# A change to a kernel

A Trainium2 kernel in Tile. Each change is traced through the code before it is run; then its result is given, and at the end why.

## The inputs

From the reference program:

~~~python
D_MODEL = 1024
BATCH = 1
SEQ = 1024
DEPTH = 2
N_A_LAYERS = DEPTH // 2
N_B_LAYERS = DEPTH - N_A_LAYERS
CONV_WIDTH = 31
N_HEADS = 16
HEAD_DIM = D_MODEL // N_HEADS
D_FF = 4 * D_MODEL
D_PLE = 256
Q_BLOCK = 128
EPS = 1e-6
NEG_BIG = -1e30
kernel_name = "yoco_conformer_fox_hybrid"
_drawn_inputs = setup_inputs
def setup_inputs(seed: int = 0) -> dict:
    key = jax.random.key(seed)
    ks = jax.random.split(key, 32)
    f32 = jnp.float32
    nrm = lambda k, shape, scale: (jax.random.normal(k, shape, f32) * scale)
    gain = lambda k, shape: 1.0 + 0.05 * jax.random.normal(k, shape, f32)
    D = D_MODEL
    x = jax.random.normal(ks[0], (BATCH, SEQ, D), f32)
    p = jax.random.normal(ks[1], (DEPTH, BATCH, SEQ, D_PLE), f32)
    mix_norm = gain(ks[2], (DEPTH, D))
    conv_w_pw1 = nrm(ks[3], (N_A_LAYERS, D, 2 * D), D ** -0.5)
    conv_b_pw1 = nrm(ks[4], (N_A_LAYERS, 2 * D), 0.02)
    conv_w_dw = nrm(ks[5], (N_A_LAYERS, CONV_WIDTH, D), CONV_WIDTH ** -0.5)
    conv_b_dw = nrm(ks[6], (N_A_LAYERS, D), 0.02)
    conv_ln_g = gain(ks[7], (N_A_LAYERS, D))
    conv_ln_b = nrm(ks[8], (N_A_LAYERS, D), 0.02)
    conv_w_pw2 = nrm(ks[9], (N_A_LAYERS, D, D), 0.5 * D ** -0.5)
    conv_b_pw2 = nrm(ks[10], (N_A_LAYERS, D), 0.02)
    kv_norm = gain(ks[11], (D,))
    w_kvf = jnp.concatenate([
        nrm(ks[12], (D, 2 * D), D ** -0.5),
        nrm(ks[13], (D, N_HEADS), 0.1 * D ** -0.5),
    ], axis=1)
    b_f = jax.random.uniform(ks[14], (N_HEADS,), f32, 1.0, 6.0)
    attn_w_q = nrm(ks[15], (N_B_LAYERS, D, D), D ** -0.5)
    attn_w_o = nrm(ks[16], (N_B_LAYERS, D, D), 0.5 * D ** -0.5)
    ffn_norm = gain(ks[17], (DEPTH, D))
    ffn_w1 = nrm(ks[18], (DEPTH, D, D_FF), D ** -0.5)
    ffn_w2 = nrm(ks[19], (DEPTH, D_FF, D), 0.5 * D_FF ** -0.5)
    ple_norm = gain(ks[20], (DEPTH, D))
    ple_w_gate = nrm(ks[21], (DEPTH, D, D), D ** -0.5)
    ple_w_proj = nrm(ks[22], (DEPTH, D_PLE, D), 0.5 * D_PLE ** -0.5)
    final_norm = gain(ks[23], (D,))
    return {"x": x, "p": p, "mix_norm": mix_norm,
            "conv_w_pw1": conv_w_pw1, "conv_b_pw1": conv_b_pw1,
            "conv_w_dw": conv_w_dw, "conv_b_dw": conv_b_dw,
            "conv_ln_g": conv_ln_g, "conv_ln_b": conv_ln_b,
            "conv_w_pw2": conv_w_pw2, "conv_b_pw2": conv_b_pw2,
            "kv_norm": kv_norm, "w_kvf": w_kvf, "b_f": b_f,
            "attn_w_q": attn_w_q, "attn_w_o": attn_w_o,
            "ffn_norm": ffn_norm, "ffn_w1": ffn_w1, "ffn_w2": ffn_w2,
            "ple_norm": ple_norm, "ple_w_gate": ple_w_gate, "ple_w_proj": ple_w_proj,
            "final_norm": final_norm}
def setup_inputs(seed=0):
    import zlib
    import numpy as np
    out = dict(_drawn_inputs(seed))
    spreads = {}
    factors = {'mix_norm': 3.218,
     'conv_b_pw1': 7.937,
     'conv_b_dw': 4.478,
     'conv_ln_g': 3.157,
     'conv_ln_b': 8.0,
     'conv_b_pw2': 2.761,
     'kv_norm': 6.634,
     'ple_norm': 8.0}
    for name, (base, spread) in spreads.items():
        noise = np.random.default_rng([zlib.crc32(name.encode()), seed]).standard_normal(out[name].shape)
        drawn = base * np.exp(spread * noise) if base else spread * noise
        out[name] = __import__('jax').numpy.asarray(drawn.astype(out[name].dtype))
    for name, factor in factors.items():
        out[name] = (out[name] * factor).astype(out[name].dtype)
    return out
~~~

## The kernel

This version passes the check below. Parts that the changes do not touch are left out, as marked.

~~~python
import itertools
from contextlib import ExitStack
import numpy as np
import concourse.bass as bass
import concourse.tile as tile
from concourse import mybir
from concourse.masks import make_identity
F32 = mybir.dt.float32
F32R = mybir.dt.float32r
BF16 = mybir.dt.bfloat16
AF = mybir.ActivationFunctionType
ALU = mybir.AluOpType
PSUM = bass.MemoryType.PSUM
DRAM = bass.MemoryType.DRAM
P = 128
D = 1024
T = 1024
KT = D // P
HB = 512
NH = T // HB
FF = 4096
NCH = FF // D
NHEAD = 16
HD = 64
CW = 31
PAD = CW - 1
KP = 2
EPS = 1e-6
NEG = -1e30
VEC = {}
# ... lines 31 to 38 left out
NVEC = _off
ONPOOL = (6,)
KSPLIT = 5
LAG = 2
SPLIT0 = 4
URGENT = 4000
class K:
    def __init__(self, ctx, tc, a):
        self.ctx, self.tc, self.nc, self.a = ctx, tc, tc.nc, a
        nc = self.nc
        self.cp = ctx.enter_context(tc.tile_pool(name="cp", bufs=1))
        self.tp = ctx.enter_context(tc.tile_pool(name="tp", bufs=4))
        self.big = ctx.enter_context(tc.tile_pool(name="big", bufs=8))
        self.dr = ctx.enter_context(tc.tile_pool(name="dr", bufs=1, space=DRAM))
        self.vec = self.cp.tile([P, NVEC], F32, name="vec")
        nc.sync.dma_start(self.vec, a["vec"])
        self.ident = self.cp.tile([P, P], F32, name="ident")
        make_identity(nc, self.ident)
        self.ones = self.cp.tile([P, P], F32, name="ones")
        nc.vector.memset(self.ones, 1.0)
        self.meanm = self.cp.tile([P, P], F32, name="meanm")
        nc.vector.memset(self.meanm, 1.0 / D)
        self.mhalf = self.cp.tile([P, 4], F32, name="mhalf")
        nc.vector.memset(self.mhalf, -0.5)
        nc.scalar.activation(self.cp.tile([P, 1], F32, name="tbl"), self.mhalf[:, 0:1], AF.Sigmoid)
    def v(self, name, k=0):
        o, n = VEC[name]
        return self.vec[:, o + k : o + k + 1]
    def pool(self, ctx, name, bufs, space=None):
        kw = {} if space is None else {"space": space}
        return ctx.enter_context(self.tc.tile_pool(name=name, bufs=bufs, reuse_waits="tile", **kw))
    def work_pools(self, ctx, n, raw=2, t=4):
        self.wp, self.raws = self.pool(ctx, f"wp{n}", 3), raw
        self.tt = self.pool(ctx, f"tt{n}", t)
    def slot(self, shape, dt, name):
        return self.big.tile(shape, dt, name=name, tag="big")
    def tmp(self, name, dt=F32, cols=HB):
        return self.tt.tile([P, cols], dt, name=name, tag="t")
    def psum_pools(self, ctx, n, mm=6):
        self.mmp = self.pool(ctx, f"mmp{n}", mm, PSUM)
        self.stp, self.stt = self.pool(ctx, f"stp{n}", 2, PSUM), "st"
    def mm(self, name, cols=HB):
        return self.mmp.tile([P, cols], F32, name=name, tag="mm")
    def split(self, src, h, l, copy=None, sub=None):
        copy = copy or self.nc.scalar.copy
        sub = sub or self.nc.vector
        copy(h, src)
        sub.tensor_tensor(l, src, h.bitcast(F32), ALU.subtract)
    def panel(self, src, kt, name, gain=None, k0=0, width=P, sub=None, pool=None, tag=None):
        nc = self.nc
        if pool is None:
            raw = self.wp.tile([P, kt * width], F32, name=f"raw_{name}", tag="raw", bufs=self.raws)
        else:
            raw = pool.tile([P, kt * width], F32, name=f"raw_{name}", tag=tag)
        nc.sync.dma_start(raw, src)
        if gain is not None:
            r3 = raw.rearrange("p (k m) -> p k m", m=width)
            o, n = VEC[gain]
            g = self.vec[:, o + k0 : o + k0 + kt].unsqueeze(2).to_broadcast([P, kt, width])
            nc.gpsimd.tensor_tensor(r3, r3, g, ALU.mult)
        wh = self.wp.tile([P, kt * width], F32R, name=f"wh_{name}", tag="wh")
        wl = self.wp.tile([P, kt * width], F32R, name=f"wl_{name}", tag="wl")
        self.split(raw, wh, wl, sub=sub)
        r = lambda t: t.rearrange("p (k m) -> p k m", m=width)
        return r(wh), r(wl)
    def mm3(self, ps, w, x, kt, k0=0, start=True, stop=True):
        wh, wl = w
        xh, xl = x
        for k in range(k0, kt):
            for n, (p, q) in enumerate(((wh, xh), (wh, xl), (wl, xh))):
                self.nc.tensor.matmul(
                    ps, p[:, k, :], q[:, k, :],
                    start=(start and k == k0 and n == 0), stop=(stop and k == kt - 1 and n == 2),
                )
    def linear(self, src, n, x, evac, name, kt=KT, sub=None, halves=(0, 1)):
        for j in range(n):
            w = self.panel(src[j], kt, f"{name}{j}", sub=sub)
            for h in halves:
                ps = self.mm(f"ps_{name}{j}_{h}")
                self.mm3(ps, w, x[h], kt)
                evac(j, h, ps)
    def bcast(self, col, name):
        nc = self.nc
        with self.tc.high_priority(offset=URGENT):
            bc = self.stp.tile([P, HB], F32, name=f"bc_{name}", tag=self.stt)
            for b in range(4):
                nc.tensor.matmul(
                    bc[:, b * P : (b + 1) * P], col[:, b : b + 1].to_broadcast([P, P]), self.ident,
                    start=True, stop=True,
                )
        return bc
    def stile(self, name):
        if self.sqp is None:
            return self.tmp(name)
        bufs = 3 if self.sqt == "pt" else 2
        return self.sqp.tile([P, HB], F32, name=name, tag=self.sqt, bufs=bufs)
    def squares(self, xs, name):
        def sq(k):
            t = self.stile(f"sq_{name}_{k}")
            self.nc.scalar.activation(t, xs(k), AF.Square)
            return t
        return sq
    def rstd(self, xs, name, late=0, ahead=URGENT):
        nc = self.nc
        sq = self.squares(xs, name)
        ps = self.stp.tile([P, HB], F32, name=f"st_{name}", tag=self.stt)
        def reduce(x, first, last):
            with self.tc.high_priority(offset=ahead):
                for b in range(4):
                    nc.tensor.matmul(
                        ps[:, b : b + 1], x[:, b * P : (b + 1) * P], self.meanm[:, 0:1],
                        start=first and b == 0, stop=last and b == 3,
                    )
        acc = self.tmp(f"acc_{name}")
        nc.scalar.activation(acc, xs(0), AF.Square)
        for k in range(1, KT - late):
            nc.vector.tensor_tensor(acc, acc, sq(k), ALU.add)
        reduce(acc, True, late == 0)
        if late:
            reduce(sq(KT - 1), False, True)
        with self.tc.high_priority(offset=URGENT):
            ms = self.tp.tile([P, 4], F32, name=f"ms_{name}", tag="ms", bufs=4)
            nc.vector.tensor_scalar(ms, ps[:, 0:4], EPS, None, ALU.add)
            r = self.tp.tile([P, 4], F32, name=f"r_{name}", tag="r", bufs=4)
            nc.gpsimd.tensor_tensor(r, ms, self.mhalf, ALU.pow)
        return r, self.bcast(r, name)
    def stats(self, hT, h, name, ahead=URGENT):
        r, ps = self.rstd(lambda k: hT[h][:, k, :], f"{name}{h}", ahead=ahead)
        bc = self.tp.tile([P, HB], F32, name=f"bs_{name}{h}", tag="bc", bufs=2)
        self.nc.scalar.copy(bc, ps)
        return r, bc
    def xpair(self, name, h, pool=None):
        pool = pool or self.big
        return tuple(
            pool.tile([P, KT, HB], F32R, name=f"{name}{q}{h}", tag="big") for q in "hl"
        )
    def operand(self, hT, h, gain, name, pool=None):
        nc = self.nc
        xh, xl = self.xpair(name, h, pool)
        for k in range(KT):
            src = hT[h][:, k, :]
            if gain is None:
                self.split(src, xh[:, k, :], xl[:, k, :])
            else:
                g = self.v(gain, k)
                nc.scalar.activation(xh[:, k, :], src, AF.Copy, scale=g)
                nc.vector.scalar_tensor_tensor(
                    xl[:, k, :], src, g, xh[:, k, :].bitcast(F32), ALU.mult, ALU.subtract
                )
        return xh, xl
    def normed(self, hT, gain, name, halves=(0, 1), pools=(None, None)):
        x = {h: self.operand(hT, h, gain, f"{name}x", pools[h]) for h in halves}
        s = {h: self.stats(hT, h, name) for h in halves}
        return x, s
    def load_x(self):
        hT = []
        src = self.a["xT"].rearrange("p (h k t) -> p h k t", h=NH, k=KT)
        for h in range(NH):
            t = self.slot([P, KT, HB], F32, f"hT{h}")
            for q in range(4):
                s = slice(q * 2, q * 2 + 2)
                self.nc.scalar.dma_start(t[:, s, :], src[:, h, s, :])
            hT.append(t)
        return hT
    def ple_proj(self, l, ahead):
        nc = self.nc
        out = self.dr.tile([KT, P, T], F32, name=f"proj{l}")
        pt = self.slot([P, 2, KP, T], F32R, f"pT{l}")
        for k in range(KP):
            with self.tc.high_priority(offset=ahead()):
                raw = self.wp.tile([P, T], F32, name=f"raw_p{l}{k}", tag="raw", bufs=self.raws)
                nc.sync.dma_start(raw, self.a["pT"][l, :, k * T : (k + 1) * T])
                self.split(raw, pt[:, 0, k, :], pt[:, 1, k, :])
        for j in range(KT):
            if j % 4 == 0:
                with self.tc.high_priority(offset=ahead()):
                    w4 = self.panel(self.a["wproj"][l, j // 4], KP, f"pj{l}{j}", width=4 * P)
            w = [t[:, :, j % 4 * P : (j % 4 + 1) * P] for t in w4]
            for h in range(NH):
                s = slice(h * HB, (h + 1) * HB)
                with self.tc.high_priority(offset=ahead()):
                    ps = self.mm(f"ps_pj{l}{j}{h}")
                    self.mm3(ps, w, (pt[:, 0, :, s], pt[:, 1, :, s]), KP)
                    t = self.tmp(f"pj{l}{j}{h}") if h else self.cv.tile([P, HB], F32, name=f"pj{l}{j}{h}", tag="pj", bufs=2)
                    nc.scalar.copy(t, ps)
                    nc.sync.dma_start(out[j, :, s], t)
        return out
    def glu(self, hT, u, cs, halves, x, s):
        nc, a = self.nc, self.a
        for c in cs:
# ... lines 229 to 256 left out
    def taps(self, u, h, onpool=()):
        nc = self.nc
        y = self.slot([P, KT, HB], F32, f"y{h}")
        for c in range(KT):
# ... lines 261 to 263 left out
            if c in onpool:
                for j in range(CW):
                    m = self.cv.tile([P, HB], F32, name=f"cm{c}{j}{h}", tag="sq", bufs=2) if j else yc
# ... lines 267 to 270 left out
            acc = [self.yp.tile([P, HB], F32, name=f"ya{i}{c}{h}", tag=f"ya{i}") for i in (0, 1)]
            for j in range(CW):
# ... lines 273 to 276 left out
                else:
                    nc.vector.tensor_scalar(
                        o, s(j), w(j), None if j else b, ALU.mult, *(() if j else (ALU.add,))
                    )
            nc.vector.tensor_tensor(yc, yc, acc[1], ALU.add)
        return y
    def ln_silu(self, y, h):
        nc = self.nc
        yk = lambda k: y[:, k, :]
        acc = self.tmp(f"acc_m{h}")
        nc.vector.tensor_tensor(acc, yk(0), yk(1), ALU.add)
        for k in range(2, KT):
            nc.vector.tensor_tensor(acc, acc, yk(k), ALU.add)
        bm = self.stp.tile([P, HB], F32, name=f"cs_m{h}", tag=self.stt)
        with self.tc.high_priority(offset=URGENT):
            nc.tensor.matmul(bm, self.meanm, acc, start=True, stop=True)
        for k in range(KT):
            nc.vector.tensor_tensor(yk(k), yk(k), bm, ALU.subtract)
        r, br = self.rstd(yk, f"ln{h}")
        for k in range(KT):
            nc.vector.scalar_tensor_tensor(yk(k), yk(k), self.v("ln_g", k), br, ALU.mult, ALU.mult)
            sg = self.stile(f"lsg{h}{k}")
            b = self.v("ln_b", k)
            nc.scalar.activation(sg, yk(k), AF.Sigmoid, bias=b)
            nc.vector.scalar_tensor_tensor(yk(k), yk(k), b, sg, ALU.add, ALU.mult)
        xh, xl = self.xpair("x1", h)
        for k in range(KT):
            self.split(yk(k), xh[:, k, :], xl[:, k, :], sub=self.subs[h] if k else None)
        return xh, xl
    def pw2(self, hT, x1, h):
        nc = self.nc
        def evac(j, h, ps):
            nc.vector.scalar_tensor_tensor(
                hT[h][:, j, :], ps, self.v("b_pw2", j), hT[h][:, j, :], ALU.add, ALU.add
            )
        self.linear(self.a["wpw2"], KT, {h: x1}, evac, f"pw2{h}", halves=(h,), sub=self.subs[h])
    def ffn(self, hT, l, halves=(0, 1), sub=None, pools=(None, None)):
        nc = self.nc
        a = self.a
        tag = f"{l}{halves[0]}"
        x, s = self.normed(hT, f"ffn{l}", f"f{tag}", halves, pools)
        for c in range(NCH):
            r = {h: self.xpair(f"r{l}{c}", h) for h in halves}
            def evac1(j, h, ps):
                t = self.tmp(f"fa{l}{c}{j}{h}")
                nc.vector.scalar_tensor_tensor(t, ps, 0.0, s[h][1], ALU.max, ALU.mult)
                rh, rl = r[h][0][:, j, :], r[h][1][:, j, :]
                nc.scalar.activation(t, t, AF.Square)
                self.split(t, rh, rl)
            def evac2(j, h, ps):
                nc.vector.tensor_tensor(hT[h][:, j, :], ps, hT[h][:, j, :], ALU.add)
            kw = dict(sub=sub, halves=halves)
            self.linear(a["wf1"][l, c * KT : (c + 1) * KT], KT, x, evac1, f"fa{tag}{c}", **kw)
            self.linear(a["wf2"][l, c], KT, r, evac2, f"fb{tag}{c}", **kw)
    def ple(self, hT, l, proj, pools=(None, None), apart=False):
        nc = self.nc
        x, s = self.normed(hT, f"ple{l}", f"g{l}", pools=pools)
        def evac(j, h, ps):
            pj = self.tmp(f"lpj{l}{j}{h}")
            nc.sync.dma_start(pj, proj[j, :, h * HB : (h + 1) * HB])
            sg = self.tmp(f"gs{l}{j}{h}")
            nc.vector.tensor_tensor(sg, ps, s[h][1], ALU.mult)
            nc.scalar.activation(sg, sg, AF.Sigmoid)
            nc.vector.tensor_tensor(sg, sg, pj, ALU.mult)
            nc.vector.tensor_tensor(hT[h][:, j, :], hT[h][:, j, :], sg, ALU.add)
        for hs in ((0,), (1,)) if apart else ((0, 1),):
            self.linear(self.a["wgate"][l], KT, x, evac, f"gt{l}{hs[0]}", halves=hs)
    def final(self, hT):
        nc = self.nc
        out = self.a["out"].rearrange("p (h k t) -> p h k t", h=NH, k=KT)
        for h in range(NH):
            r, bc = self.rstd(lambda k: hT[h][:, k, :], f"fin{h}", late=h)
            for k in range(KT):
                nc.vector.scalar_tensor_tensor(
                    hT[h][:, k, :], hT[h][:, k, :], self.v("fin", k), bc, ALU.mult, ALU.mult
                )
                if k % 2:
                    nc.sync.dma_start(out[:, h, k - 1 : k + 1, :], hT[h][:, k - 1 : k + 1, :])
    def first(self, hT):
        nc, tc = self.nc, self.tc
        self.subs = (nc.gpsimd, None)
        with ExitStack() as c1:
            self.work_pools(c1, 0)
            self.psum_pools(c1, 0, 4)
            with ExitStack() as c:
                self.cv = self.pool(c, "cv", 1)
                self.yp = self.pool(c, "yp", 1, PSUM)
                self.sqp = None
                self.wdw = self.cv.tile([P, KT, CW], F32, name="wdw")
                nc.sync.dma_start(self.wdw, self.a["wdw"].rearrange("p (k j) -> p k j", j=CW))
                u = []
                for i in range(KT):
                    t = self.cv.tile([P, PAD + T], F32, name=f"u{i}")
                    nc.vector.memset(t[:, 0:PAD], 0.0)
                    u.append(t)
                x, s = {}, {}
                self.glu(hT, u, range(KT), (0, 1), x, s)
                p0 = tc.cur_priority
                yA = self.taps(u, 0, ONPOOL)
                ahead = lambda: max(tc.cur_priority - p0 + 100, 1)
                pj0, pj1 = self.ple_proj(0, ahead), self.ple_proj(1, ahead)
                self.sqp, self.sqt = self.cv, "sq"
                with tc.high_priority(offset=1):
                    x1 = self.ln_silu(yA, 0)
                p0 = tc.cur_priority
                yB = self.taps(u, 1)
                back = tc.cur_priority - p0
            self.sqp = None
            with tc.high_priority(offset=back + 3000):
                self.pw2(hT, x1, 0)
                self.ffn(hT, 0, (0,), sub=nc.gpsimd)
            self.sqp, self.sqt = self.tp, "bc"
            x1 = self.ln_silu(yB, 1)
            self.pw2(hT, x1, 1)
            self.sqt, self.sqp = "sq", self.pool(c1, "sq0", 3)
            self.ffn(hT, 0, (1,))
            self.ple(hT, 0, pj0)
        return pj1
    def attention(self, hT):
        nc, tc, a = self.nc, self.tc, self.a
        hd = self.dr.tile([NH, P, KT * HB], F32, name="hd")
        for h in range(NH):
            nc.sync.dma_start(hd[h], hT[h].rearrange("p k t -> p (k t)"))
        cd = self.dr.tile([NHEAD, T], F32, name="cd")
        od = self.dr.tile([KT, P, T], F32, name="od")
        with ExitStack() as c2:
# ... lines 403 to 410 left out
            mask = self.cp.tile([P, P], F32, name="mask")
# ... lines 412 to 417 left out
            self.qls = [self.at.tile([P, 2, T], F32R, name=f"ql{i}", tag=f"ql{i}", bufs=1) for i in range(2)]
# ... lines 419 to 421 left out
            self.tri = self.cp.tile([P, P], F32, name="tri")
# ... lines 423 to 426 left out
            self.bfr = self.cp.tile([P, NHEAD], F32, name="bfr")
            nc.sync.dma_start(self.bfr, a["bf"].partition_broadcast(P))
            self.zf = self.cp.tile([P, KT, NHEAD], F32, name="zf")
            self.x, self.s = self.normed(hT, None, "at")
            NP = NHEAD // 2
# ... lines 432 to 436 left out
            for _ in self.project_qk(0, cur):
                pass
            late, o, self.steps = [], {}, []
            self.xo, self.hn = None, []
            fills, tail = [], 0
            units = [(p, e, u) for p in range(NP) for u in ((0, 1, 2, 3) if p == NP - 1 else (3, 2, 1, 0)) for e in range(2)]
            for i, (p, e, u) in enumerate(units):
                if i % 8 == 0:
                    for it in fills:
                        for _ in it:
                            pass
                    fills = []
                    if p % 2 == 0 and p + 2 < NP:
                        fills.append(self.project_v(p // 2 + 1, cur))
                    if p + 1 < NP:
                        fills.append(self.project_qk(p + 1, cur))
                    if p == NP - 2:
                        self.load_h(hd, 0)
                    if p == NP - 1:
                        self.load_h(hd, 1)
                    fills = [itertools.chain(*fills)]
                    cur[p, "cb"] = self.gate_rows(p, cd)
                late.append((self.scores(cur, p, e, u), cur, p, e, u))
                if len(late) > 1:
                    self.values(*late.pop(0), o, od)
                next(fills[0], None)
                if i >= 8 * (NP - 2) + 3 and tail < KSPLIT:
                    self.load_o(od, tail)
                    tail += 1
            while late:
                self.values(*late.pop(0), o, od)
            self.flush(0)
            for h in range(NH):
                for _ in self.out_product(0, KSPLIT, (h,), self.at):
                    pass
                if h == 0:
                    for p in range(KSPLIT, NP - 1):
                        self.load_o(od, p)
        c3 = ExitStack()
        self.work_pools(c3, 2)
        self.psum_pools(c3, 2)
        self.big2 = self.pool(c3, "big2", 2)
        self.sqt, self.sqp = "sq", self.pool(c3, "sq2", 3)
        for _ in self.out_product(KSPLIT, NP):
            pass
        return self.hn, c3
    def load_h(self, hd, h):
        t = self.slot([P, KT, HB], F32, f"hTb{h}")
        self.nc.sync.dma_start(t.rearrange("p k t -> p (k t)"), hd[h])
        self.hn.append(t)
    def load_o(self, od, p):
        if self.xo is None:
            self.xo = [self.xpair("xo", h) for h in range(NH)]
        raw = self.wp.tile([P, T], F32, name=f"raw_o{p}", tag="raw", bufs=self.raws)
        self.nc.sync.dma_start(raw, od[p])
        for h in range(NH):
            x = self.xo[h]
            self.split(raw[:, h * HB : (h + 1) * HB], x[0][:, p, :], x[1][:, p, :])
    def out_product(self, k0, k1, halves=(0, 1), pool=None):
        hn, xo = self.hn, self.xo
        for j in range(KT):
            w = self.panel(self.a["wo"][j][:, k0 * P : k1 * P], k1 - k0, f"wo{k0}{j}{halves[0]}", pool=pool, tag="cb")
            for h in halves:
                ps = self.mm(f"ps_wo{k0}{j}{h}")
                self.mm3(ps, w, [x[:, k0:k1, :] for x in xo[h]], k1 - k0)
                self.nc.vector.tensor_tensor(hn[h][:, j, :], ps, hn[h][:, j, :], ALU.add)
            yield
    def gates(self, cd):
        nc = self.nc
        g = self.at.tile([P, T - P], F32, name="gate0", tag="pr0")
        gr = self.at.tile([P, T], F32, name="gate1", tag="pr1")
        u, e, lt, x = (g[:, i * P : (i + 1) * P] for i in range(4))
        z = self.zf.rearrange("p b n -> p (b n)")
        nc.vector.tensor_scalar(u, z, -1.0, None, ALU.mult)
        nc.vector.tensor_tensor(u, u, z, ALU.min)
        nc.scalar.activation(e, u, AF.Exp)
        nc.vector.tensor_scalar(u, e, 1.0, None, ALU.add)
        nc.scalar.activation(lt, u, AF.Ln)
        nc.vector.tensor_scalar(z, z, 0.0, None, ALU.min)
# ... lines 516 to 520 left out
        N = NHEAD
# ... lines 522 to 525 left out
        st = self.stp.tile([P, HB], F32, name="st_c", tag=self.stt)
        nc.tensor.matmul(st[:, 0:P], self.tri, z, start=True, stop=False)
        nc.tensor.matmul(st[:, N:P], self.ones, x[:, N:P], start=False, stop=True)
        ctok = self.cp.tile([P, KT, N], F32, name="ctok")
        nc.vector.tensor_copy(ctok.rearrange("p b n -> p (b n)"), st[:, 0:P])
        rows = gr[0:N, :]
        for h in range(NH):
            st = self.stp.tile([P, HB], F32, name=f"st_r{h}", tag=self.stt)
# ... lines 534 to 538 left out
    def gate_rows(self, p, cd):
        out = []
        for e in range(2):
            n = 2 * p + e
            cb = self.at.tile([P, T], F32, name=f"cb{n}", tag="cb")
            self.nc.sync.dma_start(cb, cd[n : n + 1, :].partition_broadcast(P))
            out.append(cb)
        return out
    def project_v(self, g, dst):
        nc, a, x, s = self.nc, self.a, self.x, self.s
        W, src, kp = (4 * HD + NHEAD, a["wv0"], 3) if g == 0 else (4 * HD, a["wv"][g - 1], 4)
# ... lines 550 to 553 left out
        V = self.slot([P, KT, 4, P], F32R, f"V{g}")
        dst[f"V{g}"] = V
        for j in range(KT):
# ... lines 557 to 575 left out
            if j % 2:
                yield
    def project_qk(self, p, dst):
        nc, a, x, s = self.nc, self.a, self.x, self.s
        lo, hi = slice(0, HD), slice(HD, P)
        qk = self.slot([P, 4, T], F32R, f"qk{p}")
        ql = self.qls[p % 2]
        dst[p] = (qk, ql)
# ... lines 584 to 608 left out
    def scores(self, cur, p, e, u):
# ... lines 610 to 613 left out
        pr = [self.at.tile([P, T - (1 - b) * P], F32, name=f"pr{n}{u}{b}", tag=f"pr{b}") for b in range(2)]
        for b in range(2):
            i = 2 * u + b
            W = (i + 1) * P
# ... lines 618 to 621 left out
            sm = self.tp.tile([P, 8], F32, name=f"sm{n}{i}", tag="sm", bufs=6)
            m = 0
            for lo in range(0, W, HB):
                hi = min(lo + HB, W)
                cols = max(hi - lo, 256)
                ps = self.sp.tile([P, HB], F32, name=f"s{n}{i}{lo}", tag="s")
# ... lines 628 to 643 left out
    def values(self, pr, cur, p, e, u, o, od):
        nc = self.nc
        n = 2 * p + e
        V = cur[f"V{p // 2}"]
        r, r2 = slice(e * HD, (e + 1) * HD), slice((1 - e) * HD, (2 - e) * HD)
        po = None
        def product(jp, pt):
            nonlocal po
            if jp == 0:
                po = self.pop.tile([P, 256], F32, name=f"po{n}{u}", tag="po")
            for jj in range(2):
                j = 2 * jp + jj
                c = (1 - jj) * 256
                for q in range(2):
                    nc.tensor.matmul(
                        po, V[:, j, n % 4, :], pt[:, q, c : c + 256],
                        start=(j == 0 and q == 0), stop=(jp == u and jj == 1 and q == 1),
                    )
            if jp < u:
                return
            if e == 0:
                o[p, u] = self.tmp(f"o{p}{u}", cols=256)
            ot = o[p, u]
            t = self.tmp(f"po{n}{u}", cols=256)
            nc.scalar.copy(t[r], po[r2])
            nc.vector.tensor_tensor(ot[r], po[r], t[r], ALU.add)
            if e == 1:
                if p < NHEAD // 2 - 1:
                    nc.sync.dma_start(od[p, :, u * 256 : (u + 1) * 256], ot)
                else:
                    h, c = u // 2, slice((u % 2) * 256, (u % 2 + 1) * 256)
                    self.split(ot, self.xo[h][0][:, p, c], self.xo[h][1][:, p, c])
        for jp in range(u + 1):
            ps = self.trp.tile([P, HB], F32, name=f"t{n}{u}{jp}", tag="t")
            pt = self.at.tile([P, 2, HB], F32R, name=f"pt{n}{u}{jp}", tag="pt", bufs=3)
            f = P if jp == u else 0
            for jj in range(2):
                for b in range(2):
                    if jp == u and jj > b:
                        continue
                    c = (1 - jj) * 256 + b * P
                    j = 2 * jp + jj
                    nc.tensor.transpose(ps[:, c : c + P], pr[b][:, j * P : (j + 1) * P], self.ident)
            if f:
                nc.gpsimd.memset(pt[:, :, 0:P].bitcast(F32), 0.0)
            self.split(ps[:, f:HB], pt[:, 0, f:HB], pt[:, 1, f:HB])
            self.steps.append((product, jp, pt))
            self.flush(LAG)
    def flush(self, lag):
        while len(self.steps) > lag:
            f, jp, pt = self.steps.pop(0)
            f(jp, pt)
def build(tc, a):
    with ExitStack() as ctx:
        k = K(ctx, tc, a)
        with ExitStack() as c:
            k.psum_pools(c, 9)
            hT = k.load_x()
        pj1 = k.first(hT)
        hT, c = k.attention(hT)
        with c:
            pools = (None, k.big2)
            k.ffn(hT, 1, pools=pools)
            k.ple(hT, 1, pj1, pools=pools, apart=True)
            k.final(hT)
def _panels(w, width=P):
    kk, m = w.shape
    return np.ascontiguousarray(
        w.reshape(kk // P, P, m // width, width).transpose(2, 1, 0, 3)
    ).reshape(m // width, P, kk // P * width)
def _halves(x):
    return np.ascontiguousarray(
        x.T.reshape(KT, P, NH, HB).transpose(1, 2, 0, 3)
    ).reshape(P, NH * KT * HB)
def prep(inputs):
    i = {n: np.asarray(v) for n, v in inputs.items()}
    col = lambda v: v.reshape(-1, P).T
    wkvf = i["w_kvf"]
    vec = np.concatenate(
        [col(i["mix_norm"][0]), col(i["mix_norm"][1]), col(i["conv_b_pw1"][0]), col(i["conv_b_dw"][0]),
         col(i["conv_ln_g"][0]), col(i["conv_ln_b"][0]), col(i["conv_b_pw2"][0]), col(i["kv_norm"]),
         col(i["ffn_norm"][0]), col(i["ffn_norm"][1]), col(i["ple_norm"][0]), col(i["ple_norm"][1]),
         col(i["final_norm"])], axis=1)
    return {
        "xT": _halves(i["x"][0]),
        "vec": np.ascontiguousarray(vec),
        "wdw": np.ascontiguousarray(i["conv_w_dw"][0].T.reshape(KT, P, CW).transpose(1, 0, 2)).reshape(P, KT * CW),
        "pT": np.stack([
            np.ascontiguousarray(i["p"][l, 0].T.reshape(KP, P, T).transpose(1, 0, 2)).reshape(P, KP * T)
            for l in range(2)]),
        "wproj": np.stack([_panels(i["ple_w_proj"][l], 4 * P) for l in range(2)]),
        "wgate": np.stack([_panels(i["ple_w_gate"][l]) for l in range(2)]),
        "wpw1": _panels(i["conv_w_pw1"][0]),
        "wpw2": _panels(i["conv_w_pw2"][0]),
        "wf1": np.stack([_panels(i["ffn_w1"][l]) for l in range(2)]),
        "wf2": np.stack([
            np.stack([_panels(i["ffn_w2"][l, c * D : (c + 1) * D]) for c in range(NCH)]) for l in range(2)]),
        "wq": _panels(i["attn_w_q"][0]),
        "wk": _panels(np.ascontiguousarray(wkvf[:, :D])),
        "wv0": _panels(np.concatenate([wkvf[:, D : D + 4 * HD], wkvf[:, 2 * D :]], axis=1), 4 * HD + NHEAD)[0],
        "wv": _panels(np.ascontiguousarray(wkvf[:, D + 4 * HD : 2 * D]), 4 * HD),
        "bf": i["b_f"].reshape(1, NHEAD),
        "wo": _panels(i["attn_w_o"][0]),
    }
def unpack(o):
    return np.ascontiguousarray(
        o.reshape(P, NH, KT, HB).transpose(1, 3, 2, 0)
    ).reshape(1, T, D)
def kernel(**inputs):
    import concourse.bacc as _bacc
    from concourse.bass_utils import run_bass_kernel_spmd as _run
    nc = _bacc.Bacc(
        "TRN2", target_bir_lowering=False, num_devices=1, dynamic_dma_scratch_size=1024
    )
    arrays = prep(inputs)
    aps = {
        n: nc.dram_tensor(f"in_{n}", v.shape, mybir.dt.from_np(v.dtype), kind="ExternalInput").ap()
        for n, v in arrays.items()
    }
    aps["out"] = nc.dram_tensor("out", (P, NH * KT * HB), F32, kind="ExternalOutput").ap()
    with tile.TileContext(nc, schedule_with_timeline_sim=True) as tc:
        build(tc, aps)
    r = _run(nc, [{f"in_{n}": v for n, v in arrays.items()}], core_ids=[0])
    return unpack(r.results[0]["out"])
~~~

## The check

Each version is built for the chip and then run in the instruction-level simulator with its race detector on. The run must end, and the outputs must be finite and agree with the reference within bounds. A version can fail by a data race, a semaphore race, a deadlock, NaN or inf, wrong values, a read of memory that it has not written, or a refusal by the build. The simulator fills memory that was never written with NaN and refuses most reads of bytes that still belong to an earlier tile. Tile gives a tile its slot at its first write; tiles of one tag take their slots in the order in which the code first writes them, while other ready work may be reordered; a deadlock over slots is found when the kernel is built.

## Change 1, to the kernel above

~~~diff
--- before.py
+++ after.py
@@ -101,7 +101,7 @@
         self.split(raw, wh, wl, sub=sub)
         r = lambda t: t.rearrange("p (k m) -> p k m", m=width)
         return r(wh), r(wl)
-    def mm3(self, ps, w, x, kt, k0=0, start=True, stop=True):
+    def mm3(self, ps, w, x, kt, k0=0, start=True, stop=True, more=False):
         wh, wl = w
         xh, xl = x
         for k in range(k0, kt):
@@ -109,6 +109,7 @@
                 self.nc.tensor.matmul(
                     ps, p[:, k, :], q[:, k, :],
                     start=(start and k == k0 and n == 0), stop=(stop and k == kt - 1 and n == 2),
+                    skip_group_check=more,
                 )
     def linear(self, src, n, x, evac, name, kt=KT, sub=None, halves=(0, 1)):
         for j in range(n):
@@ -186,8 +187,8 @@
                     xl[:, k, :], src, g, xh[:, k, :].bitcast(F32), ALU.mult, ALU.subtract
                 )
         return xh, xl
-    def normed(self, hT, gain, name, halves=(0, 1), pools=(None, None)):
-        x = {h: self.operand(hT, h, gain, f"{name}x", pools[h]) for h in halves}
+    def normed(self, hT, gain, name, halves=(0, 1)):
+        x = {h: self.operand(hT, h, gain, f"{name}x") for h in halves}
         s = {h: self.stats(hT, h, name) for h in halves}
         return x, s
     def load_x(self):
@@ -310,11 +311,11 @@
                 hT[h][:, j, :], ps, self.v("b_pw2", j), hT[h][:, j, :], ALU.add, ALU.add
             )
         self.linear(self.a["wpw2"], KT, {h: x1}, evac, f"pw2{h}", halves=(h,), sub=self.subs[h])
-    def ffn(self, hT, l, halves=(0, 1), sub=None, pools=(None, None)):
+    def ffn(self, hT, l, halves=(0, 1), sub=None):
         nc = self.nc
         a = self.a
         tag = f"{l}{halves[0]}"
-        x, s = self.normed(hT, f"ffn{l}", f"f{tag}", halves, pools)
+        x, s = self.normed(hT, f"ffn{l}", f"f{tag}", halves)
         for c in range(NCH):
             r = {h: self.xpair(f"r{l}{c}", h) for h in halves}
             def evac1(j, h, ps):
@@ -328,9 +329,216 @@
             kw = dict(sub=sub, halves=halves)
             self.linear(a["wf1"][l, c * KT : (c + 1) * KT], KT, x, evac1, f"fa{tag}{c}", **kw)
             self.linear(a["wf2"][l, c], KT, r, evac2, f"fb{tag}{c}", **kw)
-    def ple(self, hT, l, proj, pools=(None, None), apart=False):
-        nc = self.nc
-        x, s = self.normed(hT, f"ple{l}", f"g{l}", pools=pools)
+    def weight(self, A, t, p, name, pool, sub):
+        nc = self.nc
+        src = {1: A[0], 2: A[1], 4: A[3], 7: A[2]}.get(p, t)
+        if p == 5:
+            nc.vector.tensor_tensor(t, A[2], A[3], ALU.add)
+        elif p == 6:
+            nc.vector.tensor_tensor(t, t, A[0], ALU.subtract)
+        elif p == 3:
+            nc.vector.tensor_tensor(t, A[1], t, ALU.subtract)
+        elif p == 7:
+            nc.vector.tensor_tensor(A[2], A[0], A[2], ALU.subtract)
+        w = pool.tile([P, 2, 2, HB], F32R, name=f"w{name}", tag="w", bufs=3)
+        self.split(src, w[:, 0], w[:, 1], sub=sub)
+        r = lambda v: v.rearrange("p (k m) -> p k m", m=P)
+        return [(r(w[:, 0, n, :]), r(w[:, 1, n, :])) for n in range(2)]
+    def norm4(self, dst, src, gain, k0, bc):
+        for k in range(4):
+            self.nc.vector.scalar_tensor_tensor(
+                dst[:, k], src[:, k0 + k, :], self.v(gain, k0 + k), bc, ALU.mult, ALU.mult
+            )
+    def parts(self, src, xh, xl, sub=None):
+        for q in range(2):
+            s = slice(2 * q, 2 * q + 2)
+            self.split(src[:, s], xh[:, s], xl[:, s], sub=sub)
+        return xh, xl
+    def diff(self, d, a, b):
+        for q in range(2):
+            s = slice(2 * q, 2 * q + 2)
+            self.nc.vector.tensor_tensor(d[:, s], a[:, s], b[:, s], ALU.subtract)
+    def block(self, name):
+        return self.slot([P, 2, 4, HB], F32R, name)
+    def tokens_first(self, hT, gain, name):
+        hd = self.dr.tile([NH, P, KT * HB], F32, name=f"hd_{name}")
+        self.nc.sync.dma_start(hd[0], hT[0].rearrange("p k t -> p (k t)"))
+        bc = self.stats(hT, 0, name)[1]
+        f = self.slot([P, 2, 4, HB], F32, f"z0{name}")
+        x = {}
+        for p, i in ((1, 0), (2, 1)):
+            self.norm4(f[:, i], hT[0], gain, 4 * i, bc)
+            t = self.block(f"x{name}{p}")
+            x[p] = self.parts(f[:, i], t[:, 0], t[:, 1])
+        return hT, x, f, hd, gain, name
+    def tokens_rest(self, hT, x, f, hd, gain, name):
+        nc = self.nc
+        nc.sync.dma_start(hd[1], hT[1].rearrange("p k t -> p (k t)"))
+        xd = self.dr.tile([P, 2, 4, HB], F32, name=f"xd_{name}")
+        bc = self.stats(hT, 1, name)[1]
+        g = self.slot([P, 2, 4, HB], F32, f"z1{name}")
+        def new(p, src):
+            t = self.block(f"x{name}{p}")
+            x[p] = self.parts(src, t[:, 0], t[:, 1])
+        def later():
+            nc.sync.dma_start(xd[:, 0], x[2][0].bitcast(F32))
+            nc.sync.dma_start(xd[:, 1], x[2][1].bitcast(F32))
+            self.norm4(g[:, 1], hT[1], gain, 4, bc)
+            self.diff(f[:, 0], g[:, 1], f[:, 0])
+            new(6, f[:, 0])
+            new(3, g[:, 1])
+            self.diff(g[:, 0], g[:, 1], g[:, 0])
+            self.diff(f[:, 1], f[:, 1], f[:, 0])
+            new(7, g[:, 0])
+            new(4, f[:, 1])
+            t = self.block(f"x{name}2b")
+            nc.sync.dma_start(t.bitcast(F32), xd)
+            x[2] = (t[:, 0], t[:, 1])
+        self.norm4(g[:, 0], hT[1], gain, 0, bc)
+        self.diff(f[:, 0], g[:, 0], f[:, 0])
+        new(5, f[:, 0])
+        return later
+    def seven(self, w, x, n, k4, name, done, order=(1, 2, 5, 6, 3, 7, 4), between=None):
+        bank = {}
+        for p in order:
+            first = p in (1, 5, 2)
+            chain = {1: 0, 6: 0, 7: 0, 4: 0, 5: 1, 3: 1, 2: 2}[p]
+            xp = x(p)
+            for i in range(n):
+                if first:
+                    bank[chain, i] = self.mm(f"ps{name}_{chain}{p}{i}")
+                ps = bank[chain, i]
+                self.mm3(ps, w(p, i), xp, k4, start=first, more=not first)
+                done(p, i, ps)
+            if between:
+                between(p)
+    def ffn_both(self, l, first):
+        nc, a = self.nc, self.a
+        rd = self.dr.tile([8, 16, P, HB], F32, name=f"rd{l}")
+        with ExitStack() as c:
+            self.mmp = self.stp = self.pool(c, f"mmf{l}", 8, PSUM)
+            self.stt = "mm"
+            self.sqp = None
+            sp = self.pool(c, f"sw{l}", 2)
+            wr = self.pool(c, f"wr{l}", 4)
+            hT, x, _, hd, gain, name = first
+            with ExitStack() as c1:
+                self.tt = self.pool(c1, f"ev{l}", 16)
+                raw = {}
+                def load(g):
+                    if g % 2:
+                        t = self.slot([P, 4, 2, HB], F32, f"rwa{l}{g}")
+                        raw[g] = [t[:, b] for b in range(4)]
+                    else:
+                        raw[g] = [wr.tile([P, 2, HB], F32, name=f"rwa{l}{g}{b}", tag="wr") for b in range(4)]
+                    for b in range(4):
+                        m, q = b // 2, b % 2
+                        nc.sync.dma_start(
+                            raw[g][b],
+                            a["wf1"][l, 2 * g + 16 * m : 2 * g + 16 * m + 2, :, q * HB : (q + 1) * HB]
+                            .rearrange("n p f -> p n f"),
+                        )
+                load(0)
+                load(1)
+                rest = []
+                def between(p):
+                    if p == 1:
+                        rest.append(self.tokens_rest(*first))
+                    elif p == 2:
+                        rest[0]()
+                self.ffn_in(l, (0, 1), raw, sp, x, rd, between)
+                for g in range(2, 8):
+                    load(g)
+                    self.ffn_in(l, (g,), raw, sp, x, rd)
+            with ExitStack() as c2:
+                wq = self.pool(c2, f"wq{l}", 8)
+                hT = []
+                def load_h():
+                    h = len(hT)
+                    t = self.slot([P, KT, HB], F32, f"hTc{l}{h}")
+                    nc.sync.dma_start(t.rearrange("p k t -> p (k t)"), hd[h])
+                    hT.append(t)
+                for c in range(4):
+                    self.ffn_out(l, c, hT, load_h, wr, wq, sp, rd)
+        return hT
+    def ffn_in(self, l, gs, raw, sp, x, rd, between=None):
+        nc = self.nc
+        t = {g: sp.tile([P, 2, HB], F32, name=f"wt{l}{g}", tag="t") for g in gs}
+        ws, c = {}, [{} for _ in range(2 * len(gs))]
+        def w(p, i):
+            g = gs[i // 2]
+            if i % 2 == 0:
+                sub = nc.vector if p in ((1, 2) if between else (5, 6, 7)) else nc.gpsimd
+                ws[p, g] = self.weight(raw[g], t[g], p, f"a{l}{g}{p}", sp, sub)
+            return ws[p, g][i % 2]
+        def done(p, i, ps):
+            d, k = c[i], 2 * gs[0] + i
+            tt = lambda q: self.tmp(f"e{l}{k}{q}")
+            ve = nc.vector.tensor_tensor
+            def keep(q, t):
+                nc.sync.dma_start(rd[q, k], t)
+            def add(o):
+                ve(o, ps, o, ALU.add)
+                nc.vector.scalar_tensor_tensor(o, o, 0.0, o, ALU.max, ALU.mult)
+                return o
+            if p in (1, 5, 6):
+                o = d[p] = tt(p)
+                nc.scalar.copy(o, ps)
+            elif p == 2:
+                keep(1, add(d[1]))
+            elif p == 3:
+                o = add(d[6])
+                t1 = d["t1"] = tt(8)
+                ve(t1, o, d[1], ALU.subtract)
+                keep(5, t1)
+            elif p == 7:
+                o = add(d[5])
+                keep(3, o)
+                t2 = d["t2"] = tt(9)
+                ve(t2, o, d["t1"], ALU.subtract)
+                keep(6, t2)
+                ve(d[6], o, d[6], ALU.subtract)
+                keep(7, d[6])
+            else:
+                o = tt(p)
+                nc.scalar.activation(o, ps, AF.Relu)
+                nc.scalar.activation(o, o, AF.Square)
+                keep(2, o)
+                t4 = tt(10)
+                ve(t4, o, d["t2"], ALU.subtract)
+                keep(4, t4)
+        self.seven(w, lambda p: x[p], 2 * len(gs), 4, f"a{l}{gs[0]}", done, between=between)
+    def ffn_out(self, l, c, hT, load_h, wr, wq, sp, rd):
+        nc = self.nc
+        raws, ts, ws = [[], []], [], {}
+        for b in range(4):
+            for q in range(2):
+                pool, tag = (wq, "wq") if b > 1 else (wr, "wr")
+                raw = pool.tile([P, 2, HB], F32, name=f"rwb{l}{c}{b}{q}", tag=tag)
+                nc.sync.dma_start(raw, self.a["wf2s"][l, c, q, :, b].rearrange("p (n f) -> p n f", n=2))
+                raws[q].append(raw)
+        ts = [sp.tile([P, 2, HB], F32, name=f"wu{l}{c}{q}", tag="t") for q in range(2)]
+        def w(p, j):
+            q = j // 2
+            if j % 2 == 0:
+                ws[p, q] = self.weight(raws[q], ts[q], p, f"b{l}{c}{p}{q}", sp, nc.gpsimd)
+            return ws[p, q][j % 2]
+        def x(p):
+            o = self.block(f"rx{l}{c}{p}")
+            nc.sync.dma_start(o[:, 1].bitcast(F32), rd[p, 4 * c : 4 * c + 4].rearrange("k p t -> p k t"))
+            self.parts(o[:, 1].bitcast(F32), o[:, 0], o[:, 1])
+            if len(hT) < NH:
+                load_h()
+            return o[:, 0], o[:, 1]
+        def done(p, j, ps):
+            h, k = {1: (0, j), 2: (0, j), 5: (1, j + 4), 6: (1, j), 3: (1, j), 7: (1, j + 4), 4: (0, j + 4)}[p]
+            o = hT[h][:, k, :]
+            nc.vector.tensor_tensor(o, ps, o, ALU.add)
+        order = (1, 5, 6, 3, 7, 2, 4) if c == 3 else (1, 2, 5, 6, 3, 7, 4)
+        self.seven(w, x, 4, 4, f"b{l}{c}", done, order)
+    def ple(self, hT, l, proj, apart=()):
+        nc = self.nc
+        x, s = self.normed(hT, f"ple{l}", f"g{l}", apart or (0, 1))
         def evac(j, h, ps):
             pj = self.tmp(f"lpj{l}{j}{h}")
             nc.sync.dma_start(pj, proj[j, :, h * HB : (h + 1) * HB])
@@ -339,13 +547,13 @@
             nc.scalar.activation(sg, sg, AF.Sigmoid)
             nc.vector.tensor_tensor(sg, sg, pj, ALU.mult)
             nc.vector.tensor_tensor(hT[h][:, j, :], hT[h][:, j, :], sg, ALU.add)
-        for hs in ((0,), (1,)) if apart else ((0, 1),):
+        for hs in [(h,) for h in apart] or [(0, 1)]:
             self.linear(self.a["wgate"][l], KT, x, evac, f"gt{l}{hs[0]}", halves=hs)
-    def final(self, hT):
+    def final(self, hT, order=(0, 1)):
         nc = self.nc
         out = self.a["out"].rearrange("p (h k t) -> p h k t", h=NH, k=KT)
-        for h in range(NH):
-            r, bc = self.rstd(lambda k: hT[h][:, k, :], f"fin{h}", late=h)
+        for h in order:
+            r, bc = self.rstd(lambda k: hT[h][:, k, :], f"fin{h}", late=int(h == order[-1]))
             for k in range(KT):
                 nc.vector.scalar_tensor_tensor(
                     hT[h][:, k, :], hT[h][:, k, :], self.v("fin", k), bc, ALU.mult, ALU.mult
@@ -466,20 +674,20 @@
             while late:
                 self.values(*late.pop(0), o, od)
             self.flush(0)
-            for h in range(NH):
-                for _ in self.out_product(0, KSPLIT, (h,), self.at):
+            for k0, k1, h in ((0, KSPLIT, 0), (KSPLIT, NP, 0), (0, KSPLIT, 1)):
+                for _ in self.out_product(k0, k1, (h,), self.at):
                     pass
-                if h == 0:
+                if k0 == 0 and h == 0:
                     for p in range(KSPLIT, NP - 1):
                         self.load_o(od, p)
-        c3 = ExitStack()
-        self.work_pools(c3, 2)
-        self.psum_pools(c3, 2)
-        self.big2 = self.pool(c3, "big2", 2)
-        self.sqt, self.sqp = "sq", self.pool(c3, "sq2", 3)
-        for _ in self.out_product(KSPLIT, NP):
-            pass
-        return self.hn, c3
+        with ExitStack() as c3:
+            self.work_pools(c3, 2)
+            self.psum_pools(c3, 2)
+            self.sqp = None
+            first = self.tokens_first(self.hn, "ffn1", "f1")
+            for _ in self.out_product(KSPLIT, NP, (1,)):
+                pass
+        return first
     def load_h(self, hd, h):
         t = self.slot([P, KT, HB], F32, f"hTb{h}")
         self.nc.sync.dma_start(t.rearrange("p k t -> p (k t)"), hd[h])
@@ -700,12 +908,13 @@
             k.psum_pools(c, 9)
             hT = k.load_x()
         pj1 = k.first(hT)
-        hT, c = k.attention(hT)
-        with c:
-            pools = (None, k.big2)
-            k.ffn(hT, 1, pools=pools)
-            k.ple(hT, 1, pj1, pools=pools, apart=True)
-            k.final(hT)
+        hT = k.ffn_both(1, k.attention(hT))
+        with ExitStack() as c:
+            k.work_pools(c, 3)
+            k.psum_pools(c, 3)
+            k.sqt, k.sqp = "sq", k.pool(c, "sq3", 3)
+            k.ple(hT, 1, pj1, apart=(1, 0))
+            k.final(hT, (1, 0))
 def _panels(w, width=P):
     kk, m = w.shape
     return np.ascontiguousarray(
@@ -738,6 +947,10 @@
         "wf1": np.stack([_panels(i["ffn_w1"][l]) for l in range(2)]),
         "wf2": np.stack([
             np.stack([_panels(i["ffn_w2"][l, c * D : (c + 1) * D]) for c in range(NCH)]) for l in range(2)]),
+        "wf2s": np.stack([
+            np.ascontiguousarray(
+                i["ffn_w2"][l].reshape(2, 4, 4, P, 2, 2, 2, P).transpose(1, 5, 3, 4, 0, 6, 2, 7)
+            ).reshape(4, 2, P, 4, D) for l in range(2)]),
         "wq": _panels(i["attn_w_q"][0]),
         "wk": _panels(np.ascontiguousarray(wkvf[:, :D])),
         "wv0": _panels(np.concatenate([wkvf[:, D : D + 4 * HD], wkvf[:, 2 * D :]], axis=1), 4 * HD + NHEAD)[0],
~~~

### Trace

1. Hunks in order.
- `mm3` gains `more`, passed as `skip_group_check`.
- `normed`, `ffn` and `ple` lose `pools`. `ple` and `final` take a half order.
- New: `weight`, `norm4`, `parts`, `diff`, `block`, `tokens_first`, `tokens_rest`, `seven`, `ffn_both`, `ffn_in`, `ffn_out`. They use tag "big" (8 slots), SBUF pools `sw`, `wr`, `ev`, `wq`, an 8-bank pool `mmf`, and DRAM tiles `hd_f1`, `xd_f1`, `rd1`.
- `attention` finishes half 0 of the output product inside `c2`. Half 1 ends in `c3`, after `tokens_first`.
- `build` calls `ffn_both`, then `ple` and `final` with (1, 0).
- `prep` adds `wf2s`.

2. Is the seven-product algebra right? With A0..A3 = A11, A12, A21, A22, `weight` yields: p5 A21+A22 = S1; p6 S1-A11 = S2; p3 A12-S2; p7 A11-A21, in place in A[2] after p5 read it; p4 A22. Both orders keep 5 before 6 before 3, and 5 before 7. For tokens, `f` = (B11, B21) and `g` = (B12, B22). x5 = B12-B11 = T1, x6 = B22-T1 = T2, x3 = B22, x7 = B22-B12, x4 = B21-T2. These are Winograd's factors with the last one negated, so C21 = U3+P4. The factors agree.

3. Does `done` in `ffn_in` form the outputs? Chain 0 holds P1, then P1+P6 = U2, then U2+P7 = U3, then U3+P4. Chain 1 holds P5, then P5+P3.
- p2: P1+P2 = C11, kept as 1.
- p3: P5+P3+U2 = C12; `t1` = C12-C11, kept as 5.
- p7: U3+P5 = C22, kept as 3; `t2` = C22-t1, kept as 6; `d[6]` = C22-C12, kept as 7.
- p4: C21, kept as 2; C21-t2, kept as 4.

`add` overwrites `d[1]` and `d[6]` with activated values, which is what the later differences need. `max(o,0)*o` is relu squared. The old factor `s[h][1]` now enters through `norm4`'s `bc`. Planes 1 to 7 are written and plane 0 is never read.

4. `ffn_out`: p1 and p2 go to (0,j), giving C11. U2 (p6) and P5+P3 (p3) go to (1,j), giving C12. P5 and U3 go to (1,j+4), giving C22. p4 goes to (0,j+4), giving C21. `hTc0` is loaded in `x(1)` and `hTc1` in the second `x` call, before p5's first use of half 1; in c=0 that second call is p2. Every output tile is met.

5. Layouts. `wf1[l, 2g+16m : +2, :, q*512:]` is output half m, contraction half q, so b = 2m+q. At g=7, m=1 the panels are 30 and 31, the last. For `wf2s`, the reshape axes are (ff half, c, k, P, m, q, n, P). Transposed they are c, q, P, m, ff half, n, k, P, so b = 2m + ff half, and the last 1024 values are n, k, column, as `(n f)` and `(k m)` expect. Chunk c uses `rd` rows 4c..4c+3, which are the same ff tiles.

6. Does continuing a PSUM group after `stop=True` accumulate? The Trainium skill's PSUM page says the stop flag has no observable effect, a start clears its whole bank, and a matmul without start adds where the bit is set. Each tile is [P, 512] F32, one full bank, so no other group clears it. p1 sets all 512 columns; 6, 7 and 4 have start false and add. The evacuating reads between them are tracked accesses of the same tile. The group check is skipped on exactly the continuing products.

7. Can the 8 PSUM slots deadlock? In gs=(0,1), p1 holds 4. `tokens_rest` then asks for `st` and `bc`, both released by reads that need no later bank. p2 uses the other 4 and releases them at its `add`. p5 takes those 4; 6 reuses chain 0; 3 frees chain 1. In c=3, product 2 comes after 3 freed four. Peak 8, no cycle.

8. "big" slots. At `tokens_first`, `xo[0]` has had its last reads, because both half-0 products are issued already. Live are hn0, hn1, the `xo[1]` pair, f, x1, x2: 7. Next, after hn0 and `xo[1]`: hn1, f, x1, x2, rwa1, g, x5 = 7. In `later`, `norm4` ends hn1's use (6), then x6 and x3 make 8. x7 waits for x2, whose readers are p2's matmuls and two stores, all issued earlier. x4 waits for g, last read by x7's split. x2b waits for f, last read by x4's split. That leaves seven x tiles plus one rwa = 8. rwa3 follows rwa1's last weight read. No tile waits on a later one.

9. Other tags. `ev` with 16: d1 4, d5 4, d6 4, then `t1` replaces d1 one by one, peak 13. The statistics need an accumulator and rotating squares while only four d1 are held. "w" 3: two tiles per product, each freed by its matmuls. "wr" 4: g=2's loads are written after g=0's last `weight`. "wq" 8 holds 4 per chunk.

10. Space. `sw` is 2x4 + 3x8 = 32 KiB, `wr` 16, `ev` or `wq` 32: 80 KiB beside `big`. The unchanged `first` stage visibly holds 32 (`wp0`) + 8 (`tt0`) + 8 x 4216 bytes of `u` + 992 bytes of `wdw` + 8 (`sq`, `pj`), about 82 KiB beside the same `big`, `cp` and `tp`. The new phase is smaller. PSUM: 8 x 2 KiB is exactly the buffer, with `c3`'s pools closed.

11. Reads and legality. `hd[1]` is stored after half 1's output product. `xd` has both planes written before x2b's load. In `x(p)` of `ffn_out`, raw data lands in `o[:,1]`; the copy reads it first, then the subtraction overwrites it at identical addresses, so overlap at an offset cannot arise. Each PSUM-reading vector instruction has one PSUM input; `gpsimd` touches only SBUF. x2b gets its F32R bytes by a DMA through an F32 view of values already rounded by `split`; the bytes are unchanged. Whether the builder objects to that producer is not visible.

12. `ple`: `operand` keeps its default pool; 2 + 4 big slots. `sq3` serves `stile`. `final` puts `late` on half 0, the last. `for c in range(4)` rebinds `c`, but the `with` statement already holds its exit. Parts of `attention` and `glu` are left out; the printed callers match the new signatures.

13. Weighing: no fault was found. The riskiest access is x7 taking x2's slot; it closes because `between(p)` runs after p2's matmuls are issued. Residual doubt lies in the F32R load by DMA and in rounding added by the differences. The forecast is a pass.

Verdict before the run: it passes the check (chance of passing: 84 in 100).

### Result

The version passed the check. It also gave the right result on a Trainium2 chip.

## Why change 1 passed

A near version was refused by the build:

~~~text
ValueError: only gpsimd can initiate dmas that cast (dtypes that differ, or float32r to float32r), but attempted to cast in_=AP(tensor=Tile(name='xf12_15037', shape=VecI64([128, 2, 4, 512]), dtype=dt.float32r, base_partition=0, manual_sbuf_range=None, manual_base_name=None, donated_from=None), offset=0, ap=[[4096, 128], [512, 4], [1, 512]], const_val=None, runtime_checks=(), dep_tracking_offset=None) to out=AP(tensor=Tile(name='xd_f1_15277', shape=VecI64([128, 2, 4, 512]), dtype=dt.float32r, base_partition=0, manual_sbuf_range=None, manual_base_name=None, donated_from=None), offset=0, ap=[[4096, 128], [512, 4], [1, 512]], const_val=None, runtime_checks=(), dep_tracking_offset=None)
[cut]
~~~

From that version to this one:

~~~diff
--- before.py
+++ after.py
@@ -375,5 +375,5 @@
         nc = self.nc
         nc.sync.dma_start(hd[1], hT[1].rearrange("p k t -> p (k t)"))
-        xd = self.dr.tile([P, 2, 4, HB], F32R, name=f"xd_{name}")
+        xd = self.dr.tile([P, 2, 4, HB], F32, name=f"xd_{name}")
         bc = self.stats(hT, 1, name)[1]
         g = self.slot([P, 2, 4, HB], F32, f"z1{name}")
@@ -382,6 +382,6 @@
             x[p] = self.parts(src, t[:, 0], t[:, 1])
         def later():
-            nc.sync.dma_start(xd[:, 0], x[2][0])
-            nc.sync.dma_start(xd[:, 1], x[2][1])
+            nc.sync.dma_start(xd[:, 0], x[2][0].bitcast(F32))
+            nc.sync.dma_start(xd[:, 1], x[2][1].bitcast(F32))
             self.norm4(g[:, 1], hT[1], gain, 4, bc)
             self.diff(f[:, 0], g[:, 1], f[:, 0])
@@ -393,5 +393,5 @@
             new(4, f[:, 1])
             t = self.block(f"x{name}2b")
-            nc.sync.dma_start(t, xd)
+            nc.sync.dma_start(t.bitcast(F32), xd)
             x[2] = (t[:, 0], t[:, 1])
         self.norm4(g[:, 0], hT[1], gain, 0, bc)
@@ -415,5 +415,5 @@
     def ffn_both(self, l, first):
         nc, a = self.nc, self.a
-        rd = self.dr.tile([8, 16, P, HB], F32R, name=f"rd{l}")
+        rd = self.dr.tile([8, 16, P, HB], F32, name=f"rd{l}")
         with ExitStack() as c:
             self.mmp = self.stp = self.pool(c, f"mmf{l}", 8, PSUM)
@@ -477,5 +477,5 @@
             ve = nc.vector.tensor_tensor
             def keep(q, t):
-                nc.sync.dma_start(rd[q, k].bitcast(F32), t)
+                nc.sync.dma_start(rd[q, k], t)
             def add(o):
                 ve(o, ps, o, ALU.add)
@@ -526,5 +526,5 @@
         def x(p):
             o = self.block(f"rx{l}{c}{p}")
-            nc.sync.dma_start(o[:, 1], rd[p, 4 * c : 4 * c + 4].rearrange("k p t -> p k t"))
+            nc.sync.dma_start(o[:, 1].bitcast(F32), rd[p, 4 * c : 4 * c + 4].rearrange("k p t -> p k t"))
             self.parts(o[:, 1].bitcast(F32), o[:, 0], o[:, 1])
             if len(hT) < NH:
~~~

The easiest break was the float32r data that goes through DRAM. `block` makes F32R tiles, and `later` stores `x[2]` to `xd` and loads it back, while `x(p)` in `ffn_out` loads `rd` into `o[:, 1]`. All use `nc.sync.dma_start`.

The deciding rule is in the message, and the DMA page of the Trainium skill agrees: only gpsimd may start a DMA that casts, and float32r to float32r counts, because a float32r destination always casts. The passing lines give each such DMA an F32 type at both ends: `xd` and `rd` are F32, and the tile ends carry `.bitcast(F32)`.

The near run names `xf12` as source, with offset 0, and `xd_f1` as destination, both float32r. That fits `nc.sync.dma_start(xd[:, 0], x[2][0])`. The second store, `nc.sync.dma_start(t, xd)` and the `rd` load break the same rule; the build stopped before showing them (not run separately). The near `keep` was already F32 on both sides through its bitcast.

The bytes survive: `split` had already rounded the `x[2]` parts, and `o[:, 1]` is raw F32 that `parts` then splits. The Winograd order, eight PSUM banks and eight `big` slots also hold, with x7 taking x2's slot only inside `between(2)`, which runs after product 2's matmuls are issued.

The trace in hindsight. The forecast was right. Step 11 met the deciding lines but only half closed them: it left open "Whether the builder objects to that producer is not visible" and did not give the rule on sync DMAs that keeps the F32 views necessary, nor apply it to the `rd` load. The pass settles that doubt and the rounding doubt of step 13.

Step 9 is false in "two tiles per product": that holds for `gs=(0,1)` and for `ffn_out`, but groups 2 to 7 make one `w` tile per product. The three slots suffice either way. The recounts of 80 KiB, 8 banks, 8 `big` slots, panels 30 and 31, and peak 13 hold. Step 12 rests its caller check on partly unprinted functions.

To carry over. When a change routes float32r tiles through DRAM with sync DMAs, check that both ends of every store and load are F32 by declaration or bitcast, since float32r to float32r counts as a cast that only gpsimd may start.
